# A change to a kernel

A Trainium2 kernel in Tile. Each change is traced through the code before it is run; then its result is given, and at the end why.

## The inputs

From the reference program:

~~~python
D_MODEL = 1024
BATCH = 1
SEQ = 512
DEPTH = 1
N_HEADS = 8
HEAD_DIM = 64
N_KV_GROUPS = 2
HEADS_PER_GROUP = N_HEADS // N_KV_GROUPS
ATTN_WIDTH = N_HEADS * HEAD_DIM
KV_WIDTH = N_KV_GROUPS * HEAD_DIM
CMP_BLOCK = 32
CMP_STRIDE = 16
CMP_HIDDEN = 128
SEL_BLOCK = 64
SEL_TOP = 16
WINDOW = 512
Q_CHUNK = 64
FORCE_BONUS = 1.0e4
NEG_INF = -1.0e30
CONV_CH = 512
CONV_WIDTH = 31
FFN_DIM = 2816
FFN_CONV_WIDTH = 3
NORM_EPS = 1e-6
IN_SIZES = (ATTN_WIDTH, KV_WIDTH, KV_WIDTH, KV_WIDTH, KV_WIDTH, KV_WIDTH, KV_WIDTH,
            3 * N_HEADS, 2 * CONV_CH, 2 * D_MODEL)
N_IN = sum(IN_SIZES)
DEPTH_2 = 2
GRID_W = 64
Q_BLOCK = 128
EPS = 1e-6
ROPE_THETA = 10000.0
A_HEADS = 8
A_KV_HEADS = 2
A_GROUPS = A_HEADS // A_KV_HEADS
A_Q = A_HEADS * HEAD_DIM
A_KV = A_KV_HEADS * HEAD_DIM
A_OUT = A_Q
B_HEADS = 8
B_NOPE = 64
B_ROPE = 32
B_V = 64
B_Q_LORA = 256
B_KV_LORA = 128
B_OUT = B_HEADS * B_V
C_HEADS = 16
C_KV_HEADS = 4
C_GROUPS = C_HEADS // C_KV_HEADS
WINDOW_2 = 128
def setup_inputs(seed=0):
    out = dict(first_inputs(seed))
    for name, value in second_inputs(seed + 1).items():
        if name != "x":
            out[name + "_2"] = value
    return out
def setup_inputs(seed=0):
    import zlib
    import numpy as np
    out = dict(_drawn_inputs(seed))
    spreads = {}
    factors = {'cmp_pe_k': 8.0,
     'cmp_pe_v': 2.926,
     'conv_dw_b': 3.756,
     'conv_ln_g': 2.813,
     'conv_ln_b': 7.92,
     'ffn_dw_b': 4.115,
     'norm_w_2': 8.0,
     'ada_b_2': 4.52,
     'a_q_norm_2': 8.0,
     'a_k_norm_2': 8.0,
     'b_q_lora_norm_2': 8.0,
     'b_kv_lora_norm_2': 8.0,
     'b_w_uq_2': 3.18,
     'b_w_uk_2': 3.374,
     'c_sink_2': 8.0,
     'final_norm_2': 2.842}
    for name, (base, spread) in spreads.items():
        noise = np.random.default_rng([zlib.crc32(name.encode()), seed]).standard_normal(out[name].shape)
        drawn = base * np.exp(spread * noise) if base else spread * noise
        out[name] = __import__('jax').numpy.asarray(drawn.astype(out[name].dtype))
    for name, factor in factors.items():
        out[name] = (out[name] * factor).astype(out[name].dtype)
    return out
~~~

## The kernel

This version passes the check below. Parts that the changes do not touch are left out, as marked.

~~~python
from contextlib import ExitStack
import numpy as np
import concourse.bacc as bacc
import concourse.bass as bass
import concourse.tile as tile
from concourse import mybir
from concourse.bass_utils import run_bass_kernel_spmd
F32 = mybir.dt.float32
F32R = mybir.dt.float32r
I32 = mybir.dt.int32
AF = mybir.ActivationFunctionType
OP = mybir.AluOpType
AX = mybir.AxisListType
S = 512
D = 1024
KT = D // 128
FFN = 2816
FT = FFN // 128
EPS = 1e-6
BIG = 1e30
VEC = {}
for _name, _n in (("g1", 8), ("g2", 8), ("fg", 8), ("fn", 8), ("c", 8), ("nw", 16), ("adab", 48),
# ... lines 23 to 25 left out
NVEC = sum(n for _, n in VEC.values())
CST = []
# ... lines 28 to 34 left out
NCST = [sum(n for _, n in d.values()) for d in CST]
def build(ctx, tc, I, out):
    nc = tc.nc
    PE, A, V, G = nc.tensor, nc.scalar, nc.vector, nc.gpsimd
    count = [0]
    pools = {}
    PSUM = bass.MemoryType.PSUM
    def pool(name, bufs, space=None):
        p = tc.tile_pool(name=name, bufs=bufs) if space is None else tc.tile_pool(name=name, bufs=bufs, space=space)
        pools[name] = ctx.enter_context(p)
    for name, bufs in (("k", 1), ("x", 8), ("h", 47), ("m", 8), ("p", 10), ("t", 6), ("wr", 2), ("wh", 4),
                       ("wl", 4), ("b", 2), ("r", 1), ("s", 8), ("z", 4)):
        pool(name, bufs)
    for name, bufs in (("pg", 2), ("ps", 3), ("pt", 2), ("po", 1)):
        pool(name, bufs, PSUM)
    def new(p, shape=(128, 512), dt=F32, tag=None):
        count[0] += 1
        return pools[p].tile(list(shape), dt, tag=tag or p, name=f"{p}{count[0]}")
    def f(ap):
        return ap.bitcast(F32)
    cst = [new("k", (128, NCST[0]), tag="cst"), None, None]
    vec = new("k", (128, NVEC), tag="vec")
    row = new("k", (128, 144), tag="row")
    X = [new("x") for _ in range(KT)]
    nc.sync.dma_start(X[0], I["xT"][0:128, :])
    nc.sync.dma_start(vec, I["vec"])
    def cv(name, i=0, n=1):
        o = VEC[name][0] + i
        return vec[:, o:o + n]
    def cc(name, i=0, n=None):
        for t, d in zip(cst, CST):
            if name in d:
                o, m = d[name]
                return t[:, o + i:o + i + (m if n is None else n)]
    def load_constants(z):
        cst[z] = new("k", (128, max(NCST[1:])), tag="cstz")
        nc.sync.dma_start(cst[z][:, 0:NCST[z]], I[f"cst{z}"])
    ident = cc("ident")
    ones = new("k", (128, 128), tag="ones")
    V.memset(ones, 1.0)
    wpools = [[("t", "wh", "wl", G), ("t", "wh", "wl", V), ("wr", "wh", "wl", G)]]
    wcount = [0]
    def wload(src, kt, n, p=None):
# ... lines 78 to 81 left out
        raw = new(pr, (128, 512))
# ... lines 83 to 88 left out
        return [(hi[:, i * n:(i + 1) * n], lo[:, i * n:(i + 1) * n]) for i in range(kt)]
    def wsplit(src, kt, n, p=None):
        w = []
        step = max(1, 512 // n)
        for k in range(0, kt, step):
            w += wload(src[:, k:min(kt, k + step), :], min(kt, k + step) - k, n, p[k // step] if isinstance(p, list) else p)
        return w
    def mm3(ps, ls, rs, start=True, stop=True):
        n = len(ls)
        for i, ((lh, ll), (rh, rl)) in enumerate(zip(ls, rs)):
            PE.matmul(ps, ll, rh, start=start and i == 0, stop=False)
            PE.matmul(ps, lh, rl, start=False, stop=False)
            PE.matmul(ps, lh, rh, start=False, stop=stop and i == n - 1)
    gcount = [0]
    def gemm_bank():
        return new("pg")
    def wide_bank():
        gcount[0] += 1
        return new(("pg", "ps", "pg", "ps", "ps")[gcount[0] % 5])
    def split(src, scale=None, lo_engine=None, shape=(128, 512), p="h"):
        hi = new(p, shape, F32R)
        lo = new(p, shape, F32R)
        if scale is None:
            A.activation(hi, src, AF.Copy)
            (lo_engine or V).tensor_sub(lo, src, f(hi))
        else:
            A.activation(hi, src, AF.Copy, scale=scale)
            V.scalar_tensor_tensor(lo, src, scale, f(hi), op0=OP.mult, op1=OP.subtract)
        return hi, lo
    def newton(x):
        n = x.shape[1]
        y = new("s", (128, 20))[:, :n]
        t = new("s", (128, 20))[:, :n]
        V.tensor_scalar(y.bitcast(I32), x.bitcast(I32), -0.5, float(0x5F3759DF), op0=OP.mult, op1=OP.add)
        for _ in range(3):
            V.tensor_mul(t, y, y)
            V.scalar_tensor_tensor(t, t, -0.5, x, op0=OP.mult, op1=OP.mult)
            V.scalar_tensor_tensor(y, t, 1.5, y, op0=OP.add, op1=OP.mult)
        return y
    def rsqrt(src, scale, eps):
        x = new("s", (128, 20))[:, :src.shape[1]]
        V.tensor_scalar(x, src, scale, eps, op0=OP.mult, op1=OP.add)
        return newton(x)
    def row_bcast(col, tag="ps"):
        ps = new(tag)
        for i in range(col.shape[1]):
            PE.matmul(ps[:, i * 128:(i + 1) * 128], col[:, i:i + 1].to_broadcast([128, 128]), ident,
                      start=True, stop=True)
        return ps
    def to_sbuf(ps, tag="R"):
        t = new("r", tag=tag)
        V.tensor_copy(t, ps)
        return t
    class Squares:
        def __init__(self, a=0, b=512):
            self.c = slice(a, b)
            self.acc = self.last = None
        def put(self, t):
            if self.acc is None:
                self.acc = t
            else:
                if self.last is not None:
                    if not self.own:
                        t0, self.acc = self.acc, new("z", (128, 542))[:, 0:512]
                        V.tensor_add(self.acc[:, self.c], t0[:, self.c], self.last[:, self.c])
                        self.own = True
                    else:
                        V.tensor_add(self.acc[:, self.c], self.acc[:, self.c], self.last[:, self.c])
                self.last = t
        own = False
        def add(self, src, scale=1.0):
            t = new("p")
            A.activation(t[:, self.c], src[:, self.c], AF.Square, scale=scale)
            self.put(t)
        def sums(self):
            st = new("ps")
            n = 0
            for i in range(self.c.start, self.c.stop, 128):
                PE.matmul(st[:, n:n + 1], self.acc[:, i:i + 128], ones[:, 0:1], start=True, stop=False)
                PE.matmul(st[:, n:n + 1], self.last[:, i:i + 128], ones[:, 0:1], start=False, stop=True)
                n += 1
            return st[:, 0:n]
    def stack_q(src, r0, scale):
        st = new("h", dt=F32R)
        o = 64 - r0
        A.activation(st[r0:r0 + 64], src[r0:r0 + 64], AF.Copy, scale=scale)
        V.scalar_tensor_tensor(st[o:o + 64], src[r0:r0 + 64], scale, f(st[r0:r0 + 64]),
                               op0=OP.mult, op1=OP.subtract)
        return st
    def stack_k(src, r0, n=512, dst=None):
        kh, kl = dst or (new("h", dt=F32R), new("h", dt=F32R))
        o = 64 - r0
        A.activation(kh[r0:r0 + 64, :n], src[r0:r0 + 64, :n], AF.Copy)
        V.tensor_sub(kl[r0:r0 + 64, :n], src[r0:r0 + 64, :n], f(kh[r0:r0 + 64, :n]))
        A.activation(kh[o:o + 64, :n], src[r0:r0 + 64, :n], AF.Copy)
        V.tensor_copy(kl[o:o + 64, :n], f(kl[r0:r0 + 64, :n]))
        return kh, kl
    def stack_v(src, heads, dst):
        s3 = src.rearrange("p (h d) -> p h d", d=64)
        A.activation(dst[:, :, 0:64], s3, AF.Copy)
        V.tensor_sub(dst[:, :, 64:128], s3, f(dst[:, :, 0:64]))
    def transpose_bank(parts):
        ps = new("pt")
        n = 0
        for src, o in parts:
            PE.transpose(ps[:, o:o + 128], src, ident)
            n = max(n, o + 128)
        hi = new("t", dt=F32R)
        lo = new("t", dt=F32R)
        A.activation(hi[:, :n], ps[:, :n], AF.Copy)
        V.tensor_sub(lo[:, :n], ps[:, :n], f(hi[:, :n]))
        return hi, lo
    def pv(o, v, pt, a, b, pa, start, stop):
        for z, t in enumerate(pt):
            PE.matmul(o[:, a:b], v, t[:, pa:pa + b - a], start=start and z == 0, stop=stop and z == 1)
    def o_half(o, head, dst):
        r0 = 64 * (head % 2)
        z = 64 - r0
        t = new("t")
        A.activation(t[r0:r0 + 64], o[z:z + 64], AF.Copy)
        V.tensor_add(dst[r0:r0 + 64], o[r0:r0 + 64], t[r0:r0 + 64])
    xg = []
    w0 = []
    for k in range(KT):
# ... lines 213 to 216 left out
        A.activation(hi, X[k], AF.Copy, scale=cv("g1", k))
        V.scalar_tensor_tensor(lo, X[k], cv("g1", k), f(hi), op0=OP.mult, op1=OP.subtract)
        xg.append((hi, lo))
        if k in (0, 2, 4, 6):
            w0 += wload(I["w_q"][k // 4][:, 2 * k % 8:2 * k % 8 + 4, :], 4, 128, ("m", "m"))
    pkv = []
    for b in range(2):
        pkv.append(gemm_bank())
        mm3(pkv[b], w0[8 * b:8 * b + 8], xg)
    total = Squares()
    for k in range(KT):
        total.add(X[k])
    nc.sync.dma_start(cst[0], I["cst0"])
    nc.sync.dma_start(row, I["row"])
    load_constants(1)
    r1 = rsqrt(total.sums(), 1.0 / D, EPS)
    R1 = to_sbuf(row_bcast(r1))
    def gemm(src, xs, kt=KT, bank=gemm_bank):
        w = wsplit(src, kt, 128)
        ps = bank()
        mm3(ps, w, xs)
        return ps
    def windows(ps, pe):
        t = new("p")
        V.tensor_mul(t, ps, R1)
        th, tl = split(t, p="p")
        Z = []
        for z in range(2):
            zh = new("h", (128, 8, 64), F32R)
            zl = new("h", (128, 8, 64), F32R)
            pz = pe[:, 8 * z:8 * z + 8]
            A.activation(zh[:, :, 63], pz, AF.Copy)
            V.tensor_sub(zl[:, :, 63], pz, f(zh[:, :, 63]))
            for zz, ss in ((zh, th), (zl, tl)):
                V.tensor_scalar(zz[:, :, 31], pz, 0.0, None, op0=OP.mult)
                for g in range(2):
                    for o in range(2):
                        dst = zz[64 * o:64 * o + 64, :, g * 32:g * 32 + 31]
                        src = f(ss[64 * g:64 * g + 64, 16 * o:16 * o + 496]).rearrange("p (n r) -> p r n", r=16)
                        src = src[:, 8 * z:8 * z + 8, :]
                        if zz is zh:
                            V.tensor_copy(dst, src)
                        else:
                            A.activation(dst, src, AF.Copy)
            Z += [(zh[:, r, :], zl[:, r, :]) for r in range(8)]
        return Z
    def compressed(Z, w1, w2):
        hp = gemm_bank()
        for r in range(0, 16, 2):
            wcount[0] += 1
            pr, p, _, eng = wpools[0][wcount[0] % len(wpools[0])]
            raw = new(pr, (128, 2, 128))
            w = new(("wh", "wl")[r // 2 % 2], (128, 2, 256), F32R)
            nc.sync.dma_start(raw, w1[:, r:r + 2, :])
            A.activation(w[:, :, 0:128], raw, AF.Copy)
            eng.tensor_sub(w[:, :, 128:256], raw, f(w[:, :, 0:128]))
            for i in range(2):
                for z in range(2):
                    PE.matmul(hp[0:64, 0:256], Z[r + i][z], w[:, i, :], start=r + i + z == 0, stop=r + i + z == 16)
        t = new("p")
        A.activation(t[0:64, 0:256], hp[0:64, 0:256], AF.Copy)
        hp = gemm_bank()[:, 0:64]
        for z in range(2):
            PE.matmul(hp, t[0:64, z * 128:(z + 1) * 128], ident[0:64, 0:64], start=z == 0, stop=z == 1)
        pc = new("s", (128, 1))
        V.tensor_copy(pc, hp[:, 63:64])
        hid = new("p", (128, 64))
        A.activation(hid, hp, AF.Gelu_apprx_tanh, bias=pc)
        V.memset(hid[:, 31:32], 0.0)
        V.memset(hid[:, 63:64], 0.0)
        hh, hl = split(hid, shape=(128, 64), p="p")
        w2r = new("p", (128, 64))
        nc.sync.dma_start(w2r, w2)
        return (hh, hl), split(w2r, shape=(128, 64), p="p")
    KB = []
    ZK = windows(pkv[0], cv("pek", 0, 16))
    ZV = windows(pkv[1], cv("pev", 0, 16))
    for b in range(2):
        ps = gemm(I["w_q"][2 + b], xg)
        t = new("p")
        V.tensor_mul(t, ps, R1)
        KB.append([stack_k(t, 0), stack_k(t, 64)])
    def natural(w, xs, n, i, bank=gemm_bank):
        ps = bank()
        mm3(ps[:, 0:n], [(xh[:, i * 128:(i + 1) * 128], xl[:, i * 128:(i + 1) * 128]) for xh, xl in xs], w)
        return ps
    VB = []
    GN = new("k", (128, 4, 24), tag="gates")
    w = wsplit(I["w_v"], KT, 280, ("m", "h"))
    for i in range(4):
        ps = natural(w, xg, 280, i)
        t = new("p")
        A.activation(t[:, 0:280], ps[:, 0:280], AF.Copy, scale=r1[:, i:i + 1])
        vt = new("h", (128, 4, 128), F32R)
        stack_v(t[:, 0:256], 4, vt)
# ... lines 312 to 314 left out
    def conv_input(c):
        pa = gemm(I["w_u"][2 * c], xg)
        ta = new("p")
        V.tensor_mul(ta, pa, R1)
        pgt = gemm(I["w_u"][2 * c + 1], xg)
        tg = new("p")
# ... lines 321 to 329 left out
    def query_pair(m):
        ps = gemm(I["w_q"][4 + m], xg)
        t = new("p")
        V.tensor_mul(t, ps, R1)
        return [stack_q(t, 0, 0.125), stack_q(t, 64, 0.125)]
    def group_compressed(g, q):
        bias = new("b")
# ... lines 337 to 355 left out
        V.tensor_reduce(out=mx, in_=p3, op=OP.max, axis=AX.X)
        V.tensor_tensor(p3, p3, mx.unsqueeze(2).to_broadcast([128, 16, 32]), op=OP.subtract)
        A.activation(p, p, AF.Exp)
        V.tensor_reduce(out=sm, in_=p3, op=OP.add, axis=AX.X)
# ... lines 360 to 363 left out
        G.tensor_tensor(p3, p3, sm.unsqueeze(2).to_broadcast([128, 16, 32]), op=OP.mult)
        ct = new("pt")
        for i in range(4):
            PE.transpose(ct[:, i * 128:(i + 1) * 128], p[:, i * 128:(i + 1) * 128], ident)
        return split(ct)
    QG = [query_pair(0)]
    hk, w2k = compressed(ZK, I["cmp_k_w1"], I["cmp_k_w2"])
    kp = gemm_bank()
    mm3(kp[0:64, 0:64], [w2k], [hk])
    KC = new("k", (128, 2, 2, 32), F32R, "kc")
    k3 = kp[0:64, 0:64].rearrange("p (g n) -> p g n", g=2)
    A.activation(KC[0:64, :, 0], k3, AF.Copy)
    V.tensor_sub(KC[0:64, :, 1], k3, f(KC[0:64, :, 0]))
    V.tensor_copy(KC[64:128], f(KC[0:64]))
    QG[0] += query_pair(1)
    hv, w2v = compressed(ZV, I["cmp_v_w1"], I["cmp_v_w2"])
    VC = []
    for g in range(2):
        vp = gemm_bank()
        mm3(vp[0:32, 0:64], [(hv[0][:, g * 32:g * 32 + 32], hv[1][:, g * 32:g * 32 + 32])], [w2v])
        vt = new("k", (128, 1, 128), F32R, tag=f"vc{g}")
        stack_v(vp[0:32, 0:64], 1, vt[0:32])
# ... lines 386 to 389 left out
    def b1_scores(h, b, q, bias):
        g = h // 4
        u = [new("p"), new("p"), new("p")]
        P = [u[0][:, 0:128], u[1][:, 0:256], u[0][:, 128:512], u[2][:, 0:512]]
# ... lines 394 to 410 left out
        pt = transpose_bank([(P[i][:, 0:128], i * 128) for i in range(4)])
        pv(o, VB[0][:, v, :], pt, 0, 512, 0, b == 0, False)
        pt = transpose_bank([(P[i][:, 128:256], (i - 1) * 128) for i in range(1, 4)] + [(P[3][:, 384:512], 384)])
        pv(o, VB[1][:, v, :], pt, 128, 512, 0, False, False)
        pv(o, VB[3][:, v, :], pt, 384, 512, 384, False, False)
        pt = transpose_bank([(P[i][:, 256:384], (i - 2) * 128) for i in (2, 3)])
# ... lines 417 to 422 left out
    wpools[0] = [("wr", "wh", "wl", G)]
    OF = []
    prev = None
    for h in range(8):
# ... lines 427 to 433 left out
        bias = new("b")
# ... lines 435 to 437 left out
        for b in range(2):
            P = b1_scores(h, b, qs[h % 4], bias)
# ... lines 440 to 445 left out
    OS = [split(t, lo_engine=G) for t in OF]
    def merge_gates(m):
        gts = []
        for b in range(2):
            ps = gemm(I["w_g"][2 * m + b], xg)
            t = new("m" if m < 4 else "h")
            V.tensor_mul(t, ps, R1)
            gts.append(t)
        return gts
    GM = []
# ... lines 456 to 464 left out
    mp = new("ps")
    PE.matmul(mp, ones, total.acc, start=True, stop=False)
    PE.matmul(mp, ones, total.last, start=False, stop=True)
# ... lines 468 to 472 left out
    RV = to_sbuf(row_bcast(rsqrt(total.sums(), 1.0 / 512, EPS)), "R'")
    ZS = []
    for c in range(4):
        V.tensor_mul(conv[c], conv[c], RV)
        A.activation(conv[c], conv[c], AF.Silu, scale=cv("lng", c), bias=cv("lnb", c))
        ZS.append(split(conv[c]))
    MG = []
    for m in range(KT):
        gts = GM[m]
        w = wsplit(I["w_br"][m], 8, 128)
        for b, src in enumerate((OS, ZS)):
            A.activation(gts[b], gts[b], AF.Sigmoid)
            ps = wide_bank()
            mm3(ps, w[4 * b:4 * b + 4], src)
            V.tensor_mul(gts[b], ps, gts[b])
        G.tensor_add(gts[0], gts[0], gts[1])
        MG.append(split(gts[0]))
    HG = []
    total = Squares()
    for m in range(KT):
        ps = gemm(I["w_o"][m], MG, bank=wide_bank)
        V.tensor_add(X[m], X[m], ps)
        HG.append(split(X[m], cv("g2", m)))
        total.add(X[m])
    R2 = to_sbuf(row_bcast(rsqrt(total.sums(), 1.0 / D, EPS), "po"), "R'")
    ca = new("k", (128, 8), tag="ca")
    A.activation(ca, cv("c", 0, 8), AF.Silu)
    MD = [new("k", (128, 24), tag=f"md{l}") for l in range(2)]
    def modulation(l, n):
        acc = new("z", (128, 542))[:, 0:512]
        for k in range(KT):
            raw = new("z", (128, 542))[:, 0:512]
            nc.sync.dma_start(raw, I["ada_w"][l, k * 128:(k + 1) * 128, n * 512:(n + 1) * 512])
            if k == 0:
                V.tensor_scalar(acc, raw, ca[:, 0:1], None, op0=OP.mult)
            else:
                V.scalar_tensor_tensor(acc, raw, ca[:, k:k + 1], acc, op0=OP.mult, op1=OP.add)
        mp = new("po")
        for c in range(4):
            PE.matmul(mp[:, c:c + 1], acc[:, c * 128:(c + 1) * 128], ones[:, 0:1], start=True, stop=True)
        V.tensor_add(MD[l][:, 4 * n:4 * n + 4], mp[:, 0:4], cv("adab", 24 * l + 4 * n, 4))
    wpools[0] = [("wr", "wh", "wl", G), ("t", "m", "m", G)]
    for half in range(2):
        ACTV = []
        for j in range(11 * half, 11 * half + 11):
            cs = []
            for b in range(2):
                m = 2 * j + b
                ps = gemm(I["w_up"][m], HG, bank=wide_bank)
                u = new("p", (128, 514))
                V.memset(u[:, 0:2], 0.0)
                V.tensor_mul(u[:, 2:514], ps, R2)
                t = new("p")
                A.activation(t, u[:, 0:512], AF.Identity, scale=cv("fw", 3 * m), bias=cv("fb", m))
                for i in (1, 2):
                    V.scalar_tensor_tensor(t, u[:, i:i + 512], cv("fw", 3 * m + i), t, op0=OP.mult, op1=OP.add)
                cs.append(t)
            A.activation(cs[0], cs[0], AF.Silu)
            G.tensor_mul(cs[0], cs[0], cs[1])
            ACTV.append(split(cs[0]))
            if j % 11 < 6:
                modulation(half, j % 11)
        n = 7 if half else 11
        if half:
            wpools[0] = [("wr", "wh", "wl", G), ("t", "wh", "wl", G)]
        for m in range(KT):
            ps = gemm(I["w_dn"][m][:, 11 * half:11 * half + n, :], ACTV, n, wide_bank)
            V.tensor_add(X[m], X[m], ps)
    def by_halves(src, k0, k1, xs, evac, raw):
        ws = []
        wpools[0] = [(raw, "h", "h", G), (raw, "h", "h", V)]
        for th in range(2):
            c = slice(256 * th, 256 * th + 256)
            for m in range(KT):
                if th == 0:
                    ws.append(wsplit(src[m][:, k0:k1, :], k1 - k0, 128))
                ps = wide_bank()
                mm3(ps[:, 0:256], ws[m], [(a[:, c], b[:, c]) for a, b in xs])
                evac(th, m, ps[:, 0:256], c)
            wpools[0] = [("wr", "wh", "wl", G)]
            yield th, c
    def modulated(k, gain, shift, R, c):
        t = new("p")
        V.scalar_tensor_tensor(t[:, c], X[k][:, c], gain, R, op0=OP.mult, op1=OP.mult)
        if c.start == 0:
            H[k] = (new("h", dt=F32R), new("h", dt=F32R))
        hi, lo = H[k]
        A.activation(hi[:, c], t[:, c], AF.Identity, bias=shift)
        V.scalar_tensor_tensor(lo[:, c], t[:, c], shift, f(hi[:, c]), op0=OP.add, op1=OP.subtract)
    MOD = []
    for l in range(2):
        gn = new("k", (128, 8), tag=f"gnw{l}")
        V.scalar_tensor_tensor(gn, MD[l][:, 8:16], 1.0, cv("nw", 8 * l, 8), op0=OP.add, op1=OP.mult)
        MOD.append((MD[l], gn))
    md, gn = MOD[0]
    fgn = new("k", (128, 8), tag="fgn")
    V.tensor_mul(fgn, gn, cv("fg", 0, 8))
    H = [None] * KT
    sums = [[Squares(256 * th, 256 * th + 256) for _ in range(2)] for th in range(2)]
    def down(th, m, ps, c):
        V.tensor_add(X[m][:, c], X[m][:, c], ps)
        sums[th][0].add(X[m])
        sums[th][1].add(X[m], cv("fg", m))
    xr = []
    for th, c in by_halves(I["w_dn"], 18, 22, ACTV[7:], down, "t"):
        v = new("s", (128, 16))[:, 0:4]
        t = new("s", (128, 16))[:, 0:2]
        V.tensor_scalar(v[:, 0:2], sums[th][0].sums(), 1.0 / D, EPS, op0=OP.mult, op1=OP.add)
        V.tensor_scalar(t, v[:, 0:2], EPS, None, op0=OP.mult)
        V.scalar_tensor_tensor(v[:, 2:4], sums[th][1].sums(), 1.0 / D, t, op0=OP.mult, op1=OP.add)
        R = row_bcast(newton(v), "pt")
        for k in range(KT):
            modulated(k, fgn[:, k:k + 1], md[:, k:k + 1], R[:, 256:512], c)
        r0 = new("r", tag=("R", "R'")[th])
        A.activation(r0[:, c], R[:, 0:256], AF.Copy)
        xr.append((r0, c))
        if th == 0:
            wpools[0] = [("t", "wh", "wl", G), ("wr", "wh", "wl", V)]
# ... lines 591 to 603 left out
    def rope(dst, src, ctab, stab, heads, d, nb):
        cs = new("p")[:, 0:heads * d].rearrange("p (h d) -> p h d", d=d)
        sn = new("p")[:, 0:heads * d].rearrange("p (h d) -> p h d", d=d)
        V.tensor_tensor(cs, src, ctab.unsqueeze(1).to_broadcast([128, heads, d]), op=OP.mult)
        V.tensor_tensor(sn, src, stab.unsqueeze(1).to_broadcast([128, heads, d]), op=OP.mult)
        d5, c5, s5 = [t.rearrange("p h (b z d) -> p (h b) z d", b=nb, z=2) for t in (dst, cs, sn)]
        for z in range(2):
            V.tensor_tensor(d5[:, :, z], c5[:, :, z], s5[:, :, 1 - z], op=OP.add)
    KNT = new("h", (128, 4, 2, 64))
    VA, QN, KN, CN, KR = [], [], [], [], []
    ss = new("s", (128, 40), tag="ss")
    def key_values(i):
        ps = natural(wkv, H, 256, i, wide_bank)
        vt = new("h", (128, 2, 128), F32R)
        stack_v(ps[:, 128:256], 2, vt)
        VA.append(vt)
        t = new("p")
        A.activation(t[:, 0:128], ps[:, 0:128], AF.Square, scale=0.125)
        V.tensor_reduce(out=ss[:, 10 * i + 8:10 * i + 10], in_=t[:, 0:128].rearrange("p (h d) -> p h d", d=64),
                        op=OP.add, axis=AX.X)
        kn = KNT[:, i]
        rope(kn, ps[:, 0:128].rearrange("p (h d) -> p h d", d=64), tkc[:, i, :], tks[:, i, :], 2, 64, 2)
        KN.append(kn)
    def queries(i):
        ps = natural(wqa, H, 512, i, wide_bank)
        t = new("p")
        A.activation(t, ps, AF.Square, scale=0.125)
        V.tensor_reduce(out=ss[:, 10 * i:10 * i + 8], in_=t.rearrange("p (h d) -> p h d", d=64), op=OP.add, axis=AX.X)
        qn = new("h")
        rope(qn.rearrange("p (h d) -> p h d", d=64), ps.rearrange("p (h d) -> p h d", d=64), tqc[:, i, :],
             tqs[:, i, :], 8, 64, 2)
        QN.append(qn)
# ... lines 636 to 649 left out
        ps = natural(w, H, 416, i)
# ... lines 651 to 661 left out
    for r0, c in xr:
# ... lines 663 to 666 left out
    for i in range(4):
        latent_inputs(wc, i)
    def transposed(srcs, m=128, p="pt"):
        ps = new(p)
        for i, s in enumerate(srcs):
            PE.transpose(ps[0:m, i * 128:(i + 1) * 128], s, ident)
        return ps
    ps = transposed([kn.rearrange("p h d -> p (h d)") for kn in KN])
    KA = [stack_k(ps, 0), stack_k(ps, 64)]
    QS = []
    for m in range(4):
        ps = transposed([qn[:, m * 128:(m + 1) * 128] for qn in QN])
        QS += [stack_q(ps, 0, 0.125), stack_q(ps, 64, 0.125)]
    def dense_scores(qk):
        P = []
        for i in range(4):
            ps = new("ps")
            for z, (q, k) in enumerate(qk):
                PE.matmul(ps, q[:, i * 128:(i + 1) * 128], k, start=z == 0, stop=z == len(qk) - 1)
            nm = new("s", (128, 2))
            sm = new("s", (128, 2))
            V.reduce_max(out=nm[:, 0:1], in_=ps, axis=AX.X, negate=True)
            p = new("p")
            A.activation(p, ps, AF.Exp, bias=nm[:, 0:1], scale=1.0, accum_out=sm[:, 0:1])
            V.reciprocal(sm[:, 1:2], sm[:, 0:1])
            G.tensor_scalar(p, p, sm[:, 1:2], 0.0, op0=OP.mult, op1=OP.add)
            P.append(p)
        return P
    def dense_values(h, P, vs, dst):
        o = new("po")
        for j in range(4):
            pt = transpose_bank([(P[i][:, j * 128:(j + 1) * 128], i * 128) for i in range(4)])
            pv(o, vs[j], pt, 0, 512, 0, j == 0, j == 3)
        o_half(o, h, dst)
    def gate_tile(src):
        ps = gemm(src, H)
        t = new("m")
        A.activation(t, ps, AF.Silu)
        return t
    CQ, CK, KRP, QB, VM, WK = [], [], [], {}, [], []
    def latent_operands():
        for k in range(2):
            CQ.append(split(transposed([c[:, k * 128:(k + 1) * 128] for c in CN]), cv("cqg", k)))
        CK.append(split(transposed([c[:, 256:384] for c in CN]), cv("ckvg")))
        ps = transposed([c[:, 384:416] for c in CN], 32)
        KRP.extend([new("h", dt=F32R), new("h", dt=F32R)])
        A.activation(KRP[0][64:96], ps[0:32], AF.Copy)
        V.tensor_sub(KRP[1][64:96], ps[0:32], f(KRP[0][64:96]))
    def latent_queries(z):
        w = wsplit(I["w_uq"][z], 2, 384)
        for i in range(4):
            ps = gemm_bank()
            mm3(ps[:, 0:384], [(qh[:, i * 128:(i + 1) * 128], ql[:, i * 128:(i + 1) * 128]) for qh, ql in CQ], w)
            p3 = ps[:, 0:384].rearrange("p (h d) -> p h d", d=96)
            t = new("h", (128, 4, 96))
            A.activation(t[:, :, 0:64], p3[:, :, 0:64], AF.Copy)
            rope(t[:, :, 64:96], p3[:, :, 64:96], cc("rtc", i * 32, 32), cc("rts", i * 32, 32), 4, 32, 1)
            QB[z, i] = t
    def latent_values():
        w = wsplit(I["w_uv"], 1, 512)
        ch, cl = CK[0]
        for i in range(4):
            ps = gemm_bank()
            mm3(ps, [(ch[:, i * 128:(i + 1) * 128], cl[:, i * 128:(i + 1) * 128])], w)
            vs = []
            for z in range(2):
                vt = new("h", (128, 4, 128), F32R)
                stack_v(ps[:, z * 256:(z + 1) * 256], 4, vt)
                vs.append(vt)
            VM.append(vs)
        WK.append(wsplit(I["w_uk"], 1, 512)[0])
    GT = [None] * 8
    OC = []
    def dense_output(h, P, vs):
        if h % 2 == 0:
            OC.append(new("z", (128, 542))[:, 0:512])
        dst = OC[-1]
        dense_values(h, P, vs, dst)
        if h % 2:
            G.tensor_mul(dst, dst, GT[(h + 8 * (len(OC) > 4)) // 2])
            OC[-1] = split(dst, lo_engine=G)
    P = dense_scores([(QS[0], KA[0][0]), (QS[0], KA[0][1])])
    for h in range(8):
        g2 = (h + 1) // 4
        Pn = dense_scores([(QS[h + 1], KA[g2][0]), (QS[h + 1], KA[g2][1])]) if h < 7 else None
        if h < 4:
            for m in (2 * h, 2 * h + 1):
                GT[m] = gate_tile(I["w_gt"][m])
        dense_output(h, P, [v[:, h // 4, :] for v in VA])
        P = Pn
        if h == 3:
            latent_operands()
        if h == 4:
            latent_queries(0)
        if h == 5:
            latent_values()
    sc = 96 ** -0.5
    kpair = [None]
    def latent_scores(h):
        if h % 2 == 0:
            kpair[0] = gemm_bank()
            o = (h // 2) * 128
            mm3(kpair[0], [(WK[0][0][:, o:o + 128], WK[0][1][:, o:o + 128])], CK)
        r0 = 64 * (h % 2)
        ps = kpair[0]
        kh = new("h", dt=F32R)
        kl = new("h", dt=F32R)
        A.activation(kh[0:64], ps[r0:r0 + 64], AF.Copy)
        V.tensor_sub(kl[0:64], ps[r0:r0 + 64], f(kh[0:64]))
        V.tensor_copy(kh[64:96], f(KRP[0][64:96]))
        V.tensor_copy(kl[64:96], f(KRP[1][64:96]))
        ps = transposed([QB[h // 4, i][:, h % 4, :] for i in range(4)], 96)
        qh = new("h", dt=F32R)
        ql = new("h", dt=F32R)
        A.activation(qh[0:96], ps[0:96], AF.Copy, scale=sc)
        V.scalar_tensor_tensor(ql[0:96], ps[0:96], sc, f(qh[0:96]), op0=OP.mult, op1=OP.subtract)
        return dense_scores([(ql[0:96], kh[0:96]), (qh[0:96], kl[0:96]), (qh[0:96], kh[0:96])])
    def first_half(src, m):
        ps = gemm(src[m][:, 0:4, :], OC[0:4], 4)
        V.scalar_tensor_tensor(X[m], ps, md[:, 16 + m:17 + m], X[m], op0=OP.mult, op1=OP.add)
    P = latent_scores(0)
    for h in range(8):
        Pn = latent_scores(h + 1) if h < 7 else None
        dense_output(h, P, [v[h // 4][:, h % 4, :] for v in VM])
        P = Pn
        if h == 1:
            latent_queries(1)
        first_half(I["w_eo"], h)
    sums = [Squares(0, 256), Squares(256, 512)]
    def attn_out(th, m, ps, c):
        V.scalar_tensor_tensor(X[m][:, c], ps, md[:, 16 + m:17 + m], X[m][:, c], op0=OP.mult, op1=OP.add)
        sums[th].add(X[m])
    H = [None] * KT
    for th, c in by_halves(I["w_eo"], 4, 8, OC[4:], attn_out, "m"):
        R = row_bcast(rsqrt(sums[th].sums(), 1.0 / D, EPS), "pt")
        for k in range(KT):
            modulated(k, MOD[1][1][:, k:k + 1], MOD[1][0][:, k:k + 1], R[:, 0:256], c)
    md = MOD[1][0]
    VO = []
    wov = wsplit(I["w_ov"], KT, 256, ("m", "m"))
    for i in range(4):
        ps = natural(wov, H, 256, i, wide_bank)
        vt = new("h", (128, 4, 128), F32R)
        stack_v(ps[:, 0:256], 4, vt)
        VO.append(vt)
    KO = []
    for m in range(2):
        ps = gemm(I["w_ok"][m], H)
        KO += [stack_k(ps, 0), stack_k(ps, 64)]
    qpair = [None]
    def window_scores(h):
        if h % 2 == 0:
            qpair[0] = gemm(I["w_oq"][h // 2], H)
        q = stack_q(qpair[0], 64 * (h % 2), 0.125)
        kv = KO[h // 4]
        bias = new("b")
        G.tensor_scalar(bias[:, 0:384], cc("window"), cc("sl2", h, 1), 0.0, op0=OP.mult, op1=OP.add)
        nm = new("s", (128, 4), tag="wnm")
        sm = new("s", (128, 4), tag="wsm")
        sk = new("s", (128, 4), tag="wsk")
        u = [new("p"), new("p"), new("p")]
        P = [u[0][:, 0:256], u[1][:, 0:384], u[2][:, 0:384], u[0][:, 256:512]]
        for i in range(4):
            a, b = max(0, i - 1) * 128, min(4, i + 2) * 128
            w = b - a
            ps = new("ps")
            for z in range(2):
                PE.matmul(ps[:, :w], q[:, i * 128:(i + 1) * 128], kv[z][:, a:b], start=z == 0, stop=z == 1)
            o = 128 if i == 0 else 0
            p = P[i]
            V.tensor_tensor_reduce(out=p, in0=ps[:, :w], in1=bias[:, o:o + w], op0=OP.add, op1=OP.min,
                                   scale=-1.0, scalar=3e38, accum_out=nm[:, i:i + 1])
            V.tensor_scalar(nm[:, i:i + 1], nm[:, i:i + 1], nsink[:, h:h + 1], None, op0=OP.min)
            A.activation(p, p, AF.Exp, bias=nm[:, i:i + 1], scale=-1.0, accum_out=sm[:, i:i + 1])
        A.activation(sk, nm, AF.Exp, bias=row[:, 128 + h:129 + h], scale=1.0)
        V.tensor_add(sm, sm, sk)
        V.reciprocal(sm, sm)
        for i in range(4):
            G.tensor_scalar(P[i], P[i], sm[:, i:i + 1], 0.0, op0=OP.mult, op1=OP.add)
        return P
    def window_values(h, P, dst):
        o = new("po")
        def blk(i, j):
            c = (j - max(0, i - 1)) * 128
            return P[i][:, c:c + 128]
        def v(j):
            return VO[j][:, h // 4, :]
        pt = transpose_bank([(blk(0, 0), 0), (blk(1, 0), 128), (blk(2, 3), 256), (blk(3, 3), 384)])
        pv(o, v(0), pt, 0, 256, 0, True, False)
        pv(o, v(3), pt, 256, 512, 256, False, False)
        pt = transpose_bank([(blk(i, 1), i * 128) for i in range(3)])
        pv(o, v(1), pt, 0, 384, 0, False, False)
        pt = transpose_bank([(blk(i, 2), (i - 1) * 128) for i in range(1, 4)])
# ... lines 860 to 863 left out
    OC = []
    P = window_scores(0)
    for h in range(16):
        Pn = window_scores(h + 1) if h < 15 else None
# ... lines 868 to 874 left out
        P = Pn
# ... lines 876 to 878 left out
    for th, c in by_halves(I["w_oo"], 4, 8, OC[4:], attn_out, "m"):
        R = row_bcast(rsqrt(sums[th].sums(), 1.0 / D, EPS), "pt")
# ... lines 881 to 883 left out
def _cols(v):
    return v.reshape(-1, 128).T
def _kxn(w):
    k, n = w.shape
    return w.reshape(k // 128, 128, n).transpose(1, 0, 2)
def _mtiles(w):
    k, n = w.shape
    return w.reshape(k // 128, 128, n // 128, 128).transpose(2, 1, 0, 3)
def _constants():
# ... lines 893 to 895 left out
    c["sl1"] = np.tile(2.0 ** (-8.0 * np.arange(1, 9) / 8), (128, 1))
    c["sl2"] = np.tile(2.0 ** (-8.0 * np.arange(1, 17) / 16), (128, 1))
# ... lines 898 to 908 left out
    def table(pos):
        ang = pos.astype(np.float32)[:, :, None] * inv.astype(np.float32)
        return np.cos(ang), np.sin(ang)
# ... lines 912 to 924 left out
    def weave(x, y):
        x, y = _mtiles(x), _mtiles(y)
        return np.stack([x, y], 1).reshape((-1,) + x.shape[1:])
    r["xT"] = a["x"][0].T
    r["w_u"] = weave(ua, ug)
    r["w_q"] = _mtiles(np.concatenate([kc, vc, ks, kw, q], 1))
# ... lines 931 to 933 left out
        w1 = a[f"cmp_{n}_w1"][0].reshape(2, 16, 64, 128)
# ... lines 935 to 938 left out
    up = a["ffn_w_up"][0]
    r["w_up"] = weave(up[:, :FFN], up[:, FFN:])
    r["w_dn"] = _mtiles(a["ffn_w_down"][0])
# ... lines 942 to 947 left out
    r["w_gt"] = _mtiles(np.concatenate([gga, ggb], 1))
# ... lines 949 to 954 left out
    r["w_oq"] = _mtiles(o[:, :1024])
# ... lines 956 to 959 left out
    def woven(x):
        x = x.reshape(2, FT, 128, -1)
        return x.transpose(2, 1, 0, 3).reshape(128, -1)
    def pe(x):
        return x.reshape(2, 16, 64).transpose(0, 2, 1).reshape(128, 16)
# ... lines 965 to 981 left out
def kernel(**inputs):
    arrays = _arrays({k: np.asarray(v) for k, v in inputs.items()})
    nc = bacc.Bacc("TRN2", target_bir_lowering=False, num_devices=1)
    I = {}
    for name, x in arrays.items():
        I[name] = nc.dram_tensor(name, x.shape, mybir.dt.from_np(x.dtype), kind="ExternalInput").ap()
    out = nc.dram_tensor("out", (D, S), F32, kind="ExternalOutput").ap()
    with tile.TileContext(nc) as tc, ExitStack() as ctx:
        build(ctx, tc, I, out)
    r = run_bass_kernel_spmd(nc, [arrays], core_ids=[0])
    return np.ascontiguousarray(r.results[0]["out"].T)[None]
~~~

## The check

Each version is built for the chip and then run in the instruction-level simulator with its race detector on. The run must end, and the outputs must be finite and agree with the reference within bounds. A version can fail by a data race, a semaphore race, a deadlock, NaN or inf, wrong values, a read of memory that it has not written, or a refusal by the build. The simulator fills memory that was never written with NaN and refuses most reads of bytes that still belong to an earlier tile. Tile gives a tile its slot at its first write; tiles of one tag take their slots in the order in which the code first writes them, while other ready work may be reordered; a deadlock over slots is found when the kernel is built. The race detector takes semaphore waits and drains, with what follows from them, as order. Queue order serves between TensorE's matmuls and transposes, except in the row-tile case below; on another engine it does not order a compute instruction's write after an earlier compute instruction's read, whatever the distance. It also counts as data races, when nothing orders them, two engines on one PSUM bank and 32-partition quadrant, reads included; two matmuls from different row tiles of one tiling mode into one bank and quadrant; and two Pool instructions in which different Q7 cores both read or both write the same 16 partitions, the cores being counted from each operand's start partition. A wait on an engine's compute instruction covers its earlier compute instructions. Most reads of SBUF or PSUM bytes last written under another tensor's name are refused, padding included.

## Change 1, to the kernel above

~~~diff
--- before.py
+++ after.py
@@ -45,7 +45,7 @@
     for name, bufs in (("k", 1), ("x", 8), ("h", 47), ("m", 8), ("p", 10), ("t", 6), ("wr", 2), ("wh", 4),
                        ("wl", 4), ("b", 2), ("r", 1), ("s", 8), ("z", 4)):
         pool(name, bufs)
-    for name, bufs in (("pg", 2), ("ps", 3), ("pt", 2), ("po", 1)):
+    for name, bufs in (("pg", 1), ("ps", 3), ("pt", 2), ("po", 2)):
         pool(name, bufs, PSUM)
     def new(p, shape=(128, 512), dt=F32, tag=None):
         count[0] += 1
@@ -57,7 +57,7 @@
     row = new("k", (128, 144), tag="row")
     X = [new("x") for _ in range(KT)]
     nc.sync.dma_start(X[0], I["xT"][0:128, :])
-    nc.sync.dma_start(vec, I["vec"])
+    nc.sync.dma_start(vec[:, 0:8], I["vec"][:, 0:8])
     def cv(name, i=0, n=1):
         o = VEC[name][0] + i
         return vec[:, o:o + n]
@@ -104,7 +104,7 @@
         return new("pg")
     def wide_bank():
         gcount[0] += 1
-        return new(("pg", "ps", "pg", "ps", "ps")[gcount[0] % 5])
+        return new(("pg", "ps", "ps")[gcount[0] % 3])
     def split(src, scale=None, lo_engine=None, shape=(128, 512), p="h"):
         hi = new(p, shape, F32R)
         lo = new(p, shape, F32R)
@@ -227,10 +227,8 @@
     for k in range(KT):
         total.add(X[k])
     nc.sync.dma_start(cst[0], I["cst0"])
-    nc.sync.dma_start(row, I["row"])
-    load_constants(1)
     r1 = rsqrt(total.sums(), 1.0 / D, EPS)
-    R1 = to_sbuf(row_bcast(r1))
+    R1 = to_sbuf(row_bcast(r1, "pt"))
     def gemm(src, xs, kt=KT, bank=gemm_bank):
         w = wsplit(src, kt, 128)
         ps = bank()
@@ -260,7 +258,7 @@
                             A.activation(dst, src, AF.Copy)
             Z += [(zh[:, r, :], zl[:, r, :]) for r in range(8)]
         return Z
-    def compressed(Z, w1, w2):
+    def compressed(Z, w1):
         hp = gemm_bank()
         for r in range(0, 16, 2):
             wcount[0] += 1
@@ -285,14 +283,21 @@
         V.memset(hid[:, 31:32], 0.0)
         V.memset(hid[:, 63:64], 0.0)
         hh, hl = split(hid, shape=(128, 64), p="p")
-        w2r = new("p", (128, 64))
-        nc.sync.dma_start(w2r, w2)
-        return (hh, hl), split(w2r, shape=(128, 64), p="p")
+        return hh, hl
     KB = []
+    wk = [wsplit(I["w_q"][2 + b], KT, 128) for b in range(2)]
+    wv = wsplit(I["w_v"], KT, 280, ("m", "h"))
+    nc.sync.dma_start(vec[:, 8:NVEC], I["vec"][:, 8:NVEC])
+    w2r = new("z", (128, 542))[:, 0:128]
+    nc.sync.dma_start(w2r[:, 0:64], I["cmp_k_w2"])
+    nc.sync.dma_start(w2r[:, 64:128], I["cmp_v_w2"])
+    w2h, w2l = split(w2r, shape=(128, 128), p="z")
+    w2k, w2v = [(w2h[:, i:i + 64], w2l[:, i:i + 64]) for i in (0, 64)]
     ZK = windows(pkv[0], cv("pek", 0, 16))
     ZV = windows(pkv[1], cv("pev", 0, 16))
     for b in range(2):
-        ps = gemm(I["w_q"][2 + b], xg)
+        ps = new("ps")
+        mm3(ps, wk[b], xg)
         t = new("p")
         V.tensor_mul(t, ps, R1)
         KB.append([stack_k(t, 0), stack_k(t, 64)])
@@ -300,11 +305,12 @@
         ps = bank()
         mm3(ps[:, 0:n], [(xh[:, i * 128:(i + 1) * 128], xl[:, i * 128:(i + 1) * 128]) for xh, xl in xs], w)
         return ps
+    load_constants(1)
+    nc.sync.dma_start(row, I["row"])
     VB = []
     GN = new("k", (128, 4, 24), tag="gates")
-    w = wsplit(I["w_v"], KT, 280, ("m", "h"))
     for i in range(4):
-        ps = natural(w, xg, 280, i)
+        ps = natural(wv, xg, 280, i)
         t = new("p")
         A.activation(t[:, 0:280], ps[:, 0:280], AF.Copy, scale=r1[:, i:i + 1])
         vt = new("h", (128, 4, 128), F32R)
@@ -367,7 +373,7 @@
             PE.transpose(ct[:, i * 128:(i + 1) * 128], p[:, i * 128:(i + 1) * 128], ident)
         return split(ct)
     QG = [query_pair(0)]
-    hk, w2k = compressed(ZK, I["cmp_k_w1"], I["cmp_k_w2"])
+    hk = compressed(ZK, I["cmp_k_w1"])
     kp = gemm_bank()
     mm3(kp[0:64, 0:64], [w2k], [hk])
     KC = new("k", (128, 2, 2, 32), F32R, "kc")
@@ -376,7 +382,7 @@
     V.tensor_sub(KC[0:64, :, 1], k3, f(KC[0:64, :, 0]))
     V.tensor_copy(KC[64:128], f(KC[0:64]))
     QG[0] += query_pair(1)
-    hv, w2v = compressed(ZV, I["cmp_v_w1"], I["cmp_v_w2"])
+    hv = compressed(ZV, I["cmp_v_w1"])
     VC = []
     for g in range(2):
         vp = gemm_bank()
@@ -485,8 +491,9 @@
             ps = wide_bank()
             mm3(ps, w[4 * b:4 * b + 4], src)
             V.tensor_mul(gts[b], ps, gts[b])
-        G.tensor_add(gts[0], gts[0], gts[1])
+        V.tensor_add(gts[0], gts[0], gts[1])
         MG.append(split(gts[0]))
+    wpools[0] = [("wr", "wh", "wl", G), ("t", "m", "m", G)]
     HG = []
     total = Squares()
     for m in range(KT):
@@ -498,46 +505,69 @@
     ca = new("k", (128, 8), tag="ca")
     A.activation(ca, cv("c", 0, 8), AF.Silu)
     MD = [new("k", (128, 24), tag=f"md{l}") for l in range(2)]
-    def modulation(l, n):
-        acc = new("z", (128, 542))[:, 0:512]
-        for k in range(KT):
-            raw = new("z", (128, 542))[:, 0:512]
-            nc.sync.dma_start(raw, I["ada_w"][l, k * 128:(k + 1) * 128, n * 512:(n + 1) * 512])
-            if k == 0:
-                V.tensor_scalar(acc, raw, ca[:, 0:1], None, op0=OP.mult)
-            else:
-                V.scalar_tensor_tensor(acc, raw, ca[:, k:k + 1], acc, op0=OP.mult, op1=OP.add)
-        mp = new("po")
-        for c in range(4):
-            PE.matmul(mp[:, c:c + 1], acc[:, c * 128:(c + 1) * 128], ones[:, 0:1], start=True, stop=True)
-        V.tensor_add(MD[l][:, 4 * n:4 * n + 4], mp[:, 0:4], cv("adab", 24 * l + 4 * n, 4))
+    mods = [(l, n) for l in range(2) for n in range(6)]
+    pending = []
+    def modulation():
+        if mods:
+            l, n = mods.pop(0)
+            acc = new("z", (128, 542))[:, 0:512]
+            for k in range(KT):
+                raw = new("b") if k % 2 else new("z", (128, 542))[:, 0:512]
+                nc.sync.dma_start(raw, I["ada_w"][l, k * 128:(k + 1) * 128, n * 512:(n + 1) * 512])
+                if k == 0:
+                    V.tensor_scalar(acc, raw, ca[:, 0:1], None, op0=OP.mult)
+                else:
+                    V.scalar_tensor_tensor(acc, raw, ca[:, k:k + 1], acc, op0=OP.mult, op1=OP.add)
+            pending.append((l, n, acc))
+    def modulation_sums():
+        if pending:
+            l, n, acc = pending.pop(0)
+            mp = new("po")
+            for c in range(4):
+                PE.matmul(mp[:, c:c + 1], acc[:, c * 128:(c + 1) * 128], ones[:, 0:1], start=True, stop=True)
+            V.tensor_add(MD[l][:, 4 * n:4 * n + 4], mp[:, 0:4], cv("adab", 24 * l + 4 * n, 4))
+    def up(j):
+        cs = []
+        for b in range(2):
+            m = 2 * j + b
+            ps = gemm(I["w_up"][m], HG, bank=wide_bank)
+            u = new("p", (128, 514))
+            V.memset(u[:, 0:2], 0.0)
+            V.tensor_mul(u[:, 2:514], ps, R2)
+            t = new("p")
+            A.activation(t, u[:, 0:512], AF.Identity, scale=cv("fw", 3 * m), bias=cv("fb", m))
+            for i in (1, 2):
+                V.scalar_tensor_tensor(t, u[:, i:i + 512], cv("fw", 3 * m + i), t, op0=OP.mult, op1=OP.add)
+            cs.append(t)
+        A.activation(cs[0], cs[0], AF.Silu)
+        G.tensor_mul(cs[0], cs[0], cs[1])
+        ACTV.append(split(cs[0]))
     wpools[0] = [("wr", "wh", "wl", G), ("t", "m", "m", G)]
-    for half in range(2):
-        ACTV = []
-        for j in range(11 * half, 11 * half + 11):
-            cs = []
-            for b in range(2):
-                m = 2 * j + b
-                ps = gemm(I["w_up"][m], HG, bank=wide_bank)
-                u = new("p", (128, 514))
-                V.memset(u[:, 0:2], 0.0)
-                V.tensor_mul(u[:, 2:514], ps, R2)
-                t = new("p")
-                A.activation(t, u[:, 0:512], AF.Identity, scale=cv("fw", 3 * m), bias=cv("fb", m))
-                for i in (1, 2):
-                    V.scalar_tensor_tensor(t, u[:, i:i + 512], cv("fw", 3 * m + i), t, op0=OP.mult, op1=OP.add)
-                cs.append(t)
-            A.activation(cs[0], cs[0], AF.Silu)
-            G.tensor_mul(cs[0], cs[0], cs[1])
-            ACTV.append(split(cs[0]))
-            if j % 11 < 6:
-                modulation(half, j % 11)
-        n = 7 if half else 11
-        if half:
-            wpools[0] = [("wr", "wh", "wl", G), ("t", "wh", "wl", G)]
-        for m in range(KT):
-            ps = gemm(I["w_dn"][m][:, 11 * half:11 * half + n, :], ACTV, n, wide_bank)
-            V.tensor_add(X[m], X[m], ps)
+    ACTV = []
+    AHEAD = 2
+    for j in range(11 + AHEAD):
+        up(j)
+        modulation_sums()
+        if j in (1, 4, 7, 10):
+            modulation()
+    for m in range(KT):
+        ps = gemm(I["w_dn"][m][:, 0:11, :], ACTV, 11, wide_bank)
+        V.tensor_add(X[m], X[m], ps)
+        modulation_sums()
+        if m % 2:
+            modulation()
+    for j in range(11 + AHEAD, FT):
+        up(j)
+        modulation_sums()
+        if j in (14, 17, 20):
+            modulation()
+    wpools[0] = [("wr", "wh", "wl", G), ("t", "wh", "wl", G)]
+    for m in range(KT):
+        ps = gemm(I["w_dn"][m][:, 11:18, :], ACTV[11:], 7, wide_bank)
+        V.tensor_add(X[m], X[m], ps)
+        modulation_sums()
+        if m == 1:
+            modulation()
     def by_halves(src, k0, k1, xs, evac, raw):
         ws = []
         wpools[0] = [(raw, "h", "h", G), (raw, "h", "h", V)]
@@ -574,7 +604,7 @@
         sums[th][0].add(X[m])
         sums[th][1].add(X[m], cv("fg", m))
     xr = []
-    for th, c in by_halves(I["w_dn"], 18, 22, ACTV[7:], down, "t"):
+    for th, c in by_halves(I["w_dn"], 18, 22, ACTV[18:], down, "t"):
         v = new("s", (128, 16))[:, 0:4]
         t = new("s", (128, 16))[:, 0:2]
         V.tensor_scalar(v[:, 0:2], sums[th][0].sums(), 1.0 / D, EPS, op0=OP.mult, op1=OP.add)
@@ -745,21 +775,6 @@
         if h % 2:
             G.tensor_mul(dst, dst, GT[(h + 8 * (len(OC) > 4)) // 2])
             OC[-1] = split(dst, lo_engine=G)
-    P = dense_scores([(QS[0], KA[0][0]), (QS[0], KA[0][1])])
-    for h in range(8):
-        g2 = (h + 1) // 4
-        Pn = dense_scores([(QS[h + 1], KA[g2][0]), (QS[h + 1], KA[g2][1])]) if h < 7 else None
-        if h < 4:
-            for m in (2 * h, 2 * h + 1):
-                GT[m] = gate_tile(I["w_gt"][m])
-        dense_output(h, P, [v[:, h // 4, :] for v in VA])
-        P = Pn
-        if h == 3:
-            latent_operands()
-        if h == 4:
-            latent_queries(0)
-        if h == 5:
-            latent_values()
     sc = 96 ** -0.5
     kpair = [None]
     def latent_scores(h):
@@ -784,13 +799,28 @@
     def first_half(src, m):
         ps = gemm(src[m][:, 0:4, :], OC[0:4], 4)
         V.scalar_tensor_tensor(X[m], ps, md[:, 16 + m:17 + m], X[m], op0=OP.mult, op1=OP.add)
-    P = latent_scores(0)
+    def extra(todo):
+        for x in todo.split():
+            if x[0] == "g":
+                GT[int(x[1])] = gate_tile(I["w_gt"][int(x[1])])
+            elif x == "O":
+                latent_operands()
+            elif x[0] == "Q":
+                latent_queries(int(x[1]))
+            elif x == "V":
+                latent_values()
+    P = dense_scores([(QS[0], KA[0][0]), (QS[0], KA[0][1])])
+    for h, todo in enumerate(("g0 g1", "g2", "g3 O", "g4", "Q0", "V", "g5", "g6")):
+        g2 = (h + 1) // 4
+        Pn = dense_scores([(QS[h + 1], KA[g2][0]), (QS[h + 1], KA[g2][1])]) if h < 7 else latent_scores(0)
+        extra(todo)
+        dense_output(h, P, [v[:, h // 4, :] for v in VA])
+        P = Pn
     for h in range(8):
         Pn = latent_scores(h + 1) if h < 7 else None
         dense_output(h, P, [v[h // 4][:, h % 4, :] for v in VM])
         P = Pn
-        if h == 1:
-            latent_queries(1)
+        extra(("g7", "Q1", "", "", "", "", "", "")[h])
         first_half(I["w_eo"], h)
     sums = [Squares(0, 256), Squares(256, 512)]
     def attn_out(th, m, ps, c):
~~~

### Trace

**Step 1. Hunks in order.**
- PSUM pools: `pg` 2→1, `po` 1→2, with `ps` 3 and `pt` 2 unchanged.
- The first `vec` DMA is cut to columns 0:8.
- `wide_bank` now cycles `pg, ps, ps`.
- The `row` and `cst1` loads move later. R1's broadcast moves to `pt`.
- `compressed` loses `w2`. `wk` (tags `wh`/`wl`), `wv` (`m`/`h`), the rest of `vec` and the joint `w2r/w2h/w2l` (`z`) come before `windows`. KB uses `ps`.
- The gts add moves to V. `wpools` for `w_o` gains `m` entries.
- FFN: `modulation` and `modulation_sums` are split, with raws in `z`/`b`. `up(j)` runs 13, then down 0:11, then 9 more, then down 11:18. The last slice is `ACTV[18:]`.
- Attention: `extra(todo)` spreads the gates, O, Q0, V and Q1. `latent_scores(0)` moves before the last `dense_output` of the first loop.

**Step 2. PSUM total and vec.** Banks are 1+3+2+2 = 8, which fits the eight the Trainium skill (PSUM page) gives. `g1` is the first VEC entry with 8 columns, so `cv("g1", k)` reads 0..7, all written. The remaining columns are loaded before `cv("pek", 0, 16)`. `ident` comes from `cst0`, loaded before `row_bcast`. `row` and `cst1` are loaded before the VB loop. These close.

**Step 3. Do two live `pkv` tiles fit one `pg` slot?** `pkv[1]` is first written after `pkv[0]` is released, and that release needs `V.tensor_mul(t, ps, R1)`. R1 needs `total.sums()` (`ps`) and a `pt` bank, neither of which depends on `pkv[1]`. The multiply's output has tag `p`, and earlier `p` tiles are the squares, which are also independent. The last four `m` tiles of `wv` wait for `m` slots held by `w0` until `pkv[1]` finishes, and `wv` low parts (`h`) come before the windows' `zh` in tag order. The release of `pkv[0]` needs no `h` tile. So `pkv[0]` leaves, `pkv[1]` runs, `m` frees and `wv` proceeds. No cycle.

**Step 4. wk, wv and w2.** Each `wk` has 8 k-tiles in steps of 4, so two `wh` and two `wl`; both together take 4 of 4. No other `wh` write stands between them and `mm3(ps, wk[b], xg)`. `h` at VB: xg 16, wv low 8, Z 8, KB 8, vt 4 = 44 of 47. `w2h` and `w2l` hold two `z` slots until VC. Calls and tags inside `conv_input` are left out, so `z` pressure there is not judged. Operands `w2h[:, i:i+64]` are 128×64 and suit `mm3(kp[0:64, 0:64], …)`.

**Step 5. FFN counts.** Thirteen `up` calls give 26 `h` tiles plus HG 16 = 42 of 47. After the first down pass 22 free; at the end 16+22 = 38. `ACTV` has 13 entries against 11 weights, and `zip` stops at 11 with `n = len(ls)`. In the second pass `ACTV[11:]` meets 7 weights, k-tiles 11..17. `ACTV[18:]` meets 18..21. These match.
Modulation calls: j = 1,4,7,10 (4); m = 1,3,5,7 (4); j = 14,17,20 (3); m = 1 (1): 12 in all. Each pending entry is summed one iteration later: m=7's at j=13, j=20's at j=21, the last at m=2. All of MD is written before MOD. `z` holds acc and raws, and `po` has two banks. Closes.

**Step 6. First attention loop.** O at h=2, Q0 at h=4 and V at h=5 precede `latent_scores(0)` at h=7, so CK, QB[0,i] and WK exist. At h=7 the GT index is 7//2 = 3, made at h=2. The second loop at h=1 uses GT[4], made at h=3.
`latent_scores(0)` takes the single `pg` slot as `kpair[0]`, and it is still read by `latent_scores(1)`. Does `g6`, coded between, block? Its bank waits for `pg`; its output is tag `m` and its weights `wh`/`wl`. `latent_scores(1)` writes `h`, `pt`, `ps`, `p` and `s` tiles. The `h` tiles of `dense_output(7)` before it need GT[3], not GT[6]. So `latent_scores(1)` can run ahead, free the bank and let `g6` go. No cycle from `g6`.

**Step 7. Second loop, h=0 and h=1.** At h=0 `g7` and `first_half(0)` follow `latent_scores(1)`, so pair 0's bank can be freed. At h=1 the code order is:
- `latent_scores(2)`: `kpair[0] = gemm_bank()`, which takes the only `pg` slot. It reads rows 0:64.
- `dense_output(1)`.
- `extra("Q1")` → `latent_queries(1)`: `ps = gemm_bank()`, then `t = new("h", (128, 4, 96))` and `A.activation(t[:, :, 0:64], p3[:, :, 0:64], AF.Copy)`.
- `first_half(1)`.

At h=2 comes `latent_scores(3)`. Being odd, it allocates no bank and reads rows 64:128 of the same tile: `A.activation(kh[0:64], ps[r0:r0 + 64], AF.Copy)` with `kh = new("h", dt=F32R)`.

**Step 8. Can `latent_scores(3)` overtake Q1, as in step 6?** Q1's first bank needs the pair-1 `kpair` released. The release needs the two reads in `latent_scores(3)`, which first write `kh` and `kl`, both tag `h`. Q1's four tiles `t` carry tag `h` too and are coded earlier, so they must be first written before `kh`. But `t` is first written from Q1's PSUM bank. The circle is: Q1 bank ← `kpair` release ← `kh` write ← `t` first write ← Q1 bank. Free `h` slots do not help, since the order of first writes within the tag is fixed.
With two `pg` slots, Q1's banks rotate through the other one, so the earlier version has no such circle.

**Step 9. Remaining places.** Q0 at h=4 of the first loop precedes any `kpair`, as do V's `gemm_bank` uses, so they are safe. `first_half(1)` also waits on `pg`, but allocates no `h`. `window_scores` keeps `qpair[0]` over two heads in `pg`; what lies between the pairs is partly left out and is not judged.

**Step 10. Weighing.** Accesses, shapes and initialisation closed where printed. The circle of step 8 uses only printed lines and the fixed first-write order, so it holds on every schedule. The build should find it before any simulation: a deadlock over the single `pg` slot and the `h` order is forecast.

Verdict before the run: it deadlocks (chance of passing: 7 in 100).

### Result

The version deadlocked.

~~~text
DeadlockException: Deadlock detected!
Tile b2965_12005 (needed by I-12006, InstTensorScalarPtr from kernel.py::853) is waiting for a slot of tag 'b' of pool 'b' (bufs=2); all of that tag's slots are held by b2914_11807, b2926_11849.
Tile wh2576_10469 (needed by I-10472, InstActivation from kernel.py::87) is waiting for a slot of tag 'wh' of pool 'wh' (bufs=4); all of that tag's slots are held by wh2324_9644, wh2514_10269, wh2517_10275, wh2536_10341.
Tile pg2519_10280 (needed by I-10281, InstMatmult from kernel.py::99) is waiting for a slot of tag 'pg' of pool 'pg' (bufs=1); all of that tag's slots are held by pg2475_10152.
Tile wr2657_10732 (needed by I-10735, InstDMACopy from kernel.py::86) is waiting for a slot of tag 'wr' of pool 'wr' (bufs=2); all of that tag's slots are held by wr2575_10468, wr2617_10604.
Tile m2789_11203 (needed by I-11206, InstDMACopy from kernel.py::86) is waiting for a slot of tag 'm' of pool 'm' (bufs=8); all of that tag's slots are held by m2365_9779, m2410_9930, m2470_10130, m2763_11089, m2768_11111, m2773_11133, m2779_11157, m2784_11180.
If the tiles on a line above must be live at the same time, raise bufs= for their tag or give some of them another tag.
  line 1019, in kernel: with tile.TileContext(nc) as tc, ExitStack() as ctx:
~~~

## Trying a fix

Step 8 found this circle. The message's `pg2519_10280` fits Q1's first bank and `pg2475_10152` the pair-1 `kpair`. Q1 must stand outside the pair: at h=0 it follows `latent_scores(1)`, which drains pair 0, and precedes `latent_scores(2)`.

~~~diff
--- before.py
+++ after.py
@@ -821,5 +821,5 @@
         dense_output(h, P, [v[h // 4][:, h % 4, :] for v in VM])
         P = Pn
-        extra(("g7", "Q1", "", "", "", "", "", "")[h])
+        extra(("g7 Q1", "", "", "", "", "", "", "")[h])
         first_half(I["w_eo"], h)
     sums = [Squares(0, 256), Squares(256, 512)]
~~~

Q1's four banks now follow the last reads of pair 0, so none waits on a later `h` tile. About 36 `h` tiles are live once `g7` lets go of `H`; with `H` it would be 52, but `g7` writes no `h` tile. `first_half(1)` writes none either. The left-out lines of the window loop, which also holds a `pg` bank over two heads, and races hidden by the build's stop remain the risk. A pass is more likely than not. Chance of passing: 77 in 100.

The patched version passed the check.

The pass confirms the move and, for this code, that `qpair[0]` and `z` pressure cause no deadlock; the patched version was not run on a chip. The patch cures the fault for the check and keeps one `pg` slot. It gives up only Q1's place one head later. The forecast's 36 and 52 recount. That `g7` and `first_half(1)` write no `h` tile rests on left-out `wload` and `wpools` lines. No other printed place needs mending.

## Why change 1 failed

The rule that decides is the check's: tiles of one tag are first written in code order. The message lists only slot waits, so the `h` link has to come from the code.

`("pg", 1)` opened the circle. The earlier kernel also coded Q1 between the two heads of pair 1, but its second `pg` slot let Q1's banks pass while the pair's bank was held.

On a chip. The build stops while the instructions are being ordered, so no program exists and nothing reaches a chip.

The trace in hindsight. The forecast of a deadlock was right, by the right cause. Step 8 decided it, on the order of events set out in step 7.

Recounted: 44 of 47 `h` tiles at VB, 42 and 38 in the FFN, and 4+4+3+1 = 12 modulation calls. Steps 3 and 4 rest partly on `wload`, which is left out, for which tags take the high and low parts.

Step 4 left the `z` pressure open, and step 9 left `qpair[0]` in the single `pg` slot open. The patched version keeps both as they were, with four `z` slots and one `pg` slot, and it passed: neither is a fault here.

To carry over. When a PSUM tag is cut to one slot, list each tile of that tag kept across later calls, and check every later tile of the tag that is coded before the kept tile's last reader. None may have to be written before something that this reader needs, directly or through other waits; here the link was a shared tag, in which Q1's first writes had to precede the reader's.
